# A change to a kernel

A Trainium2 kernel in raw Bass. Each change is traced through the code before it is run; then its result is given, and at the end why.

## The inputs

From the reference program:

~~~python
D_MODEL = 1024
BATCH = 1
SEQ = 256
DEPTH = 2
DEC_BATCH = 8
DEC_SEQ = 8
PAST_LEN = 1024
PAGE_SIZE = 128
N_A_LAYERS = DEPTH // 2
N_B_LAYERS = DEPTH - N_A_LAYERS
H_A = 8
DK_A = D_MODEL // (2 * H_A)
DV_A = D_MODEL // H_A
QK_W = H_A * DK_A
V_W = H_A * DV_A
IN_A_W = 2 * QK_W + 2 * V_W + 2 * H_A
CHUNK = 64
H_B = 8
HD_B = D_MODEL // H_B
QB_W = H_B * HD_B
BLOCK = 256
TOPK = 3
Q_BLOCK = 64
D_FF = 4 * D_MODEL
ALPHA = (2.0 * DEPTH) ** 0.25
BETA = (8.0 * DEPTH) ** -0.25
LN_EPS = 1e-5
F32 = jnp.float32
kernel_name = "yoco_mlstm_moba_decoder_step"
_drawn_inputs = setup_inputs
def setup_inputs(seed: int = 0) -> dict:
    key = jax.random.key(seed)
    ks = jax.random.split(key, 20)
    nrm = jax.random.normal
    n_pages = PAST_LEN // PAGE_SIZE
    n_used = DEC_BATCH * n_pages
    n_pool = (5 * n_used + 3) // 4
    page_table = jax.random.permutation(ks[0], n_pool)[:n_used].reshape(DEC_BATCH, n_pages).astype(jnp.int32)
    x_prompt = nrm(ks[1], (BATCH, SEQ, D_MODEL), F32)
    x_sample = nrm(ks[2], (DEC_BATCH, DEC_SEQ, D_MODEL), F32)
    state_C = 0.5 * nrm(ks[3], (N_A_LAYERS, DEC_BATCH, H_A, DK_A, DV_A), F32)
    state_n = nrm(ks[4], (N_A_LAYERS, DEC_BATCH, H_A, DK_A), F32)
    state_m = nrm(ks[5], (N_A_LAYERS, DEC_BATCH, H_A), F32)
    cache_k = nrm(ks[6], (n_pool, PAGE_SIZE, H_B, HD_B), F32)
    cache_v = nrm(ks[7], (n_pool, PAGE_SIZE, H_B, HD_B), F32)
    in_scale = jnp.concatenate([jnp.ones((2 * QK_W,), F32), jnp.full((V_W,), BETA, F32),
                                jnp.ones((V_W + 2 * H_A,), F32)]) * (D_MODEL ** -0.5)
    w_in_a = nrm(ks[8], (N_A_LAYERS, D_MODEL, IN_A_W), F32) * in_scale
    b_gate_a = jnp.concatenate([0.1 * nrm(ks[9], (N_A_LAYERS, H_A), F32),
                                3.0 + jax.random.uniform(ks[10], (N_A_LAYERS, H_A), F32, 0.0, 3.0)], axis=-1)
    w_out_a = nrm(ks[11], (N_A_LAYERS, V_W, D_MODEL), F32) * (V_W ** -0.5 * BETA)
    w_q_b = nrm(ks[12], (N_B_LAYERS, D_MODEL, QB_W), F32) * (D_MODEL ** -0.5)
    w_out_b = nrm(ks[13], (N_B_LAYERS, QB_W, D_MODEL), F32) * (QB_W ** -0.5 * BETA)
    kv_scale = jnp.concatenate([jnp.ones((QB_W,), F32), jnp.full((QB_W,), BETA, F32)]) * (D_MODEL ** -0.5)
    w_kv = nrm(ks[14], (D_MODEL, 2 * QB_W), F32) * kv_scale
    w_up = nrm(ks[15], (DEPTH, D_MODEL, D_FF), F32) * (D_MODEL ** -0.5)
    w_down = nrm(ks[16], (DEPTH, D_FF, D_MODEL), F32) * (D_FF ** -0.5 * BETA)
    ln_g = 1.0 + 0.02 * nrm(ks[17], (DEPTH, 2, D_MODEL), F32)
    ln_b = 0.02 * nrm(ks[18], (DEPTH, 2, D_MODEL), F32)
    return {"x_prompt": x_prompt, "x_sample": x_sample, "state_C": state_C, "state_n": state_n,
            "state_m": state_m, "cache_k": cache_k, "cache_v": cache_v, "page_table": page_table,
            "w_in_a": w_in_a, "b_gate_a": b_gate_a, "w_out_a": w_out_a, "w_q_b": w_q_b,
            "w_out_b": w_out_b, "w_kv": w_kv, "w_up": w_up, "w_down": w_down,
            "ln_g": ln_g, "ln_b": ln_b}
def setup_inputs(seed=0):
    import zlib
    import numpy as np
    out = dict(_drawn_inputs(seed))
    spreads = {}
    factors = {}
    for name, (base, spread) in spreads.items():
        noise = np.random.default_rng([zlib.crc32(name.encode()), seed]).standard_normal(out[name].shape)
        drawn = base * np.exp(spread * noise) if base else spread * noise
        out[name] = jnp.asarray(drawn.astype(out[name].dtype))
    for name, factor in factors.items():
        out[name] = (out[name] * factor).astype(out[name].dtype)
    return out
~~~

## The kernel

This version passes the check below. Parts that the changes do not touch are left out, as marked.

~~~python
import numpy as np
import concourse.bass as bass
from concourse import mybir
from contextlib import ExitStack
F32 = mybir.dt.float32
F32R = mybir.dt.float32r
I32 = mybir.dt.int32
ALU = mybir.AluOpType
ACT = mybir.ActivationFunctionType
AX = mybir.AxisListType
DM = 1024
NC8 = DM // 128
TP, TS = 256, 64
T = TP + TS
NB, LS = 8, 8
H = 8
DK = 64
PAGES = 8
PG = 128
BIG = 1.0e30
# ... lines 21 to 23 left out
Q_QK, Q_V, Q_O, Q_WOA, Q_MLP0, Q_WK, Q_WV, Q_WQ, Q_WOB, Q_MLP1, N_QUADS = 0, 1, 2, 3, 4, 12, 13, 14, 15, 16, 24
UPS = [Q_MLP0 + 2 * g for g in range(4)] + [Q_MLP1 + 2 * g for g in range(4)]
ACT_QUADS = sorted([Q_QK, Q_V, Q_O, Q_WK, Q_WV, Q_WQ] + UPS)
NT = 8 * N_QUADS
RAW, SPL = 4, 4
SLOPES = [2.0 ** -(h + 1) for h in range(H)]
def constants():
    p = np.arange(128)
    ident = np.eye(128, dtype=np.float32)
    ones = np.ones((128, 128), np.float32)
# ... lines 34 to 41 left out
    start[TP::LS] = True
    rows = np.zeros((128, 2 * T), np.float32)
    rows[:, 0:T] = np.where(start, 0, 1)
    rows[:, T:] = np.where(start, -BIG, 0)
    sel = np.zeros((128, 12 * 128), np.float32)
    for h in range(H):
        sel[h, h * 128:(h + 1) * 128] = 1
        sel[h, (8 + h // 2) * 128 + 64 * (h % 2):(8 + h // 2) * 128 + 64 * (h % 2) + 64] = 1
    d = np.zeros((128, 384), np.float32)
# ... lines 51 to 70 stand in the diff
    shape[axis] = n
    return v.to_broadcast(shape)
class Own:
    def __init__(self, eng, sem):
        self.eng, self.sem, self.n, self.shift = eng, sem, 0, 0
    def __call__(self, ins):
        self.n += 1
        ins.then_inc(self.sem, 1)
        self.eng.wait_ge(self.sem, self.shift + self.n)
def evac(t):
    q = t // 8
    mine = q in ACT_QUADS
    before = sum(1 for x in range(q) if (x in ACT_QUADS) == mine)
    return (0 if mine else 1), 8 * before + t % 8 + 1
def build(nc, x_prompt, x_sample, state_C, state_n, state_m, cache_k, cache_v, page_table,
          w_in_a, b_gate_a, w_out_a, w_q_b, w_out_b, w_kv, w_up, w_down, ln_g, ln_b,
          c_base, c_mlstm, c_sel, c_attn,
          y_prompt, y_sample, p_C, p_n, p_m, p_k, p_v, s_C, s_n, s_m, s_k_d, s_v_d):
    ctx = ExitStack()
    with ctx:
        at = [nc.sbuf_base + (-nc.sbuf_base) % 64]
        top = nc.sbuf_usable_end
        def put(name, shape, dt=F32, where=at):
            size = 4 * int(np.prod(shape[1:]))
            t = nc.alloc_sbuf_tensor_at(name, shape, dt, offset=where[0])
# ... lines 96 to 101 stand in the diff
        X = put("x", [128, NC8, T])
        XH = put("x_hi", [128, NC8, T], F32R)
        XL = put("x_lo", [128, NC8, T], F32R)
        qk_at = [at[0]]
        HH = put("h_hi", [128, NC8, T], F32R)
        HL = put("h_lo", [128, NC8, T], F32R)
        QA = put("q_attn", [128, H, T], F32, qk_at)
        KA = put("k_attn", [128, H, T], F32, qk_at)
        VT = put("v_tok", [128, 3, DM])
        FR = [put(f"fm{i}", [128, T]) for i in range(2)]
# ... lines 112 to 114 left out
        SQ = put("xx", [128, T])
        base = put("base", [128, 264])
        ident, ones, bmask = base[:, 0:128], base[:, 128:256], base[:, 256:264]
        lnT = put("ln_cols", [128, 64])
# ... lines 119 to 126 stand in the diff
        phase = at[0]
        a = [phase]
        C0 = put("C", [128, 4, NB, 128], F32, a)
        ewk = [a[0]]
# ... lines 131 to 135 left out
        WGL = put("wg_lo", [128, 8, 128], F32R, ewk)
# ... lines 137 to 155 left out
        m0 = small[:, 0:8]
        ael = small[:, 8:16]
        mnew = small[:, 16:25]
        atr = put("a_rows", [8, TS], F32, a)
# ... lines 160 to 166 stand in the diff
        PL = [put(f"p_logit{i}", [128, 384], F32, pr) for i in range(2)]
        PTt = [put(f"p_turned{i}", [128, 384], F32, pr) for i in range(2)]
        pst = put("p_stats", [128, 8 * 8], F32, pr)
        assert pr[0] <= b_[0]
        ln_at = [vreg]
        LT = [put(f"ln_t{i}", [128, 2, T], F32, ln_at) for i in range(2)]
        mu = put("ln_mu", [128, T], F32, ln_at)
        var = put("ln_var", [128, T], F32, ln_at)
# ... lines 175 to 193 stand in the diff
        s_raw = [sem(f"raw_loaded{i}") for i in range(RAW)]
        s_hi, s_lo, s_mm = sem("w_hi_split"), sem("w_lo_split"), sem("tile_done")
        s_ev = [sem("act_emptied"), sem("dve_emptied")]
        s_x, s_base, s_ml, s_gw, s_ln, s_n0, s_c0, s_at, s_tab = [
            sem(n) for n in ("x_in", "base_in", "mlstm_in", "gate_w_in", "ln_in", "n0_in", "c0_in", "attn_in", "table_in")]
        s_m0 = sem("m0_in")
        s_xt, s_xh, s_xl, s_xf = sem("x_turned"), sem("x_hi_done"), sem("x_lo_done"), sem("x_copied")
        s_lnt, s_lnc = sem("ln_turned"), sem("ln_copied")
        s_d, s_a, s_p = sem("dve_own"), sem("act_own"), sem("pool_own")
        s_gz, s_gh, s_gl, s_gp = sem("gate_zeroed"), sem("gate_hi"), sem("gate_lo"), sem("gate_done")
        s_gabs, s_gln, s_mt, s_emn, s_wsl, s_ws, s_al, s_aex = [
            sem(n) for n in ("gate_abs", "gate_log", "m_rows", "emn_rows", "ws_log", "ws_rows", "a_log", "a_rows_done")]
        s_colp, s_col = sem("cols_turned"), sem("cols_copied")
        s_bcp, s_bc = sem("pairs_cast"), sem("pairs_used")
        s_vt, s_vc = sem("v_turned"), sem("v_copied")
        s_sp, s_D, s_E, s_W = sem("mS_done"), sem("decay_log"), sem("decay_exp"), sem("weights_done")
        s_emp, s_emc, s_num, s_hg, s_hh, s_hl = [
            sem(n) for n in ("emn_cast", "emn_copied", "num_done", "gated", "h_hi_done", "h_lo_done")]
        s_kt, s_wk, s_km, s_cp, s_cadd, s_np, s_nadd = [
            sem(n) for n in ("k_tokens", "wsk_done", "wsk_masked_done", "c_product", "c_added", "n_product", "n_added")]
        s_cae = sem("c_decayed")
        s_sq = sem("relu_squared")
        s_st, s_lnp, s_var, s_rs, s_t, s_F, s_al2 = [
            sem(n) for n in ("sums_done", "stats_cast", "var_done", "rstd_guess", "centred", "ln_out", "x_scaled")]
        s_tp, s_tc, s_tv = sem("turn_done"), sem("turn_copied"), sem("v_turn_copied")
        s_to = [sem(f"turn_out{i}") for i in range(2)]
        s_pS, s_pmx, s_pex, s_pnm, s_pT, s_pTc, s_pV, s_pA = [
# ... lines 221 to 231 stand in the diff
        block = ctx.enter_context(nc.Block())
        def lhs_k(w):
            return w.rearrange("(k p) n -> p k n", p=128)
        win = w_in_a[0]
        def wsrc(u):
            q, j = u // 4, u % 4
            c = 256 * j
            w, c0 = {Q_QK: (win, 0), Q_V: (win, 1024), Q_O: (win, 2048), Q_WOA: (w_out_a[0], 0),
                     Q_WK: (w_kv, 0), Q_WV: (w_kv, 1024), Q_WQ: (w_q_b[0], 0), Q_WOB: (w_out_b[0], 0)}[q]
            return lhs_k(w[:, c0 + c:c0 + c + 256])
        @block.sync
        def _(sp):
            def load_unit(u, src, more=0):
                if isinstance(more, int) and u < RAW:
                    pass
                else:
                    sp.wait_ge(s_lo, 2 * (u - RAW) + 2 + 2 * more)
                sp.dma_start(raw[u % RAW][:, :, :], src).then_inc(s_raw[u % RAW], 16)
            sp.dma_start(base[:, :], c_base).then_inc(s_base, 16)
            sp.dma_start(VT[:, 0:2, :], x_prompt[0].rearrange("(t p) c -> p t c", p=128)).then_inc(s_x, 16)
            sp.dma_start(VT[0:64, 2, :], x_sample.rearrange("b t c -> (b t) c")).then_inc(s_x, 16)
            sp.dma_start(wgraw[:, :, :], lhs_k(win[:, 3072:3088])).then_inc(s_gw, 16)
# ... lines 254 to 262 left out
            sp.dma_start(lnN[0:32, :], ln_g.rearrange("l w (c p) -> (l w c) p", p=128)).then_inc(s_ln, 16)
            sp.dma_start(lnN[32:64, :], ln_b.rearrange("l w (c p) -> (l w c) p", p=128)).then_inc(s_ln, 16)
            sp.dma_start(n0[:, :], state_n[0].rearrange("b h k -> b (h k)")).then_inc(s_n0, 16)
            sp.dma_start(table[:, :], page_table.rearrange("b p -> (b p)").unsqueeze(0)).then_inc(s_tab, 16)
# ... lines 267 to 272 left out
            def mlp_loads(first, m):
                with sp.Fori(0, 4) as g:
                    for j in range(4):
                        load_unit(4 * first + j, lhs_k(w_up[m][:, bass.ds(g * 1024 + 256 * j, 256)]), 8 * g)
                    for j in range(4):
                        load_unit(4 * first + 4 + j,
                                  lhs_k(w_down[m][bass.ds(g * 1024, 1024), 256 * j:256 * j + 256]), 8 * g)
            mlp_loads(Q_MLP0, 0)
            for u in range(4 * Q_WK, 4 * Q_WK + 4):
                load_unit(u, wsrc(u))
# ... lines 283 to 304 stand in the diff
            mm = nc.tensor.matmul
            def dense(t, hi, lo, chunk_ready=None, turn=0, ev_shift=0, wait_ev=True):
                if wait_ev and t >= 2:
                    e, n = evac(t - 2)
                    pe.wait_ge(s_ev[e], n + ev_shift)
                pe.wait_ge(s_lo, t + 1 + 16 * turn)
                out = ps[t % 2][:, 0:T]
                for k in range(8):
# ... lines 313 to 316 left out
                    last = mm(out, WL[t % SPL][:, k, :], hi[:, k, :], start=False, stop=(k == 7))
                last.then_inc(s_mm, 1)
# ... lines 319 to 335 left out
            for k in range(8):
# ... lines 337 to 339 left out
                last = mm(ps[5][:, 0:T], WGL[:, k, :], XH[:, k, :], start=False, stop=(k == 7))
# ... lines 341 to 344 left out
            for j in range(4):
                last = nc.tensor.transpose(ps[7][:, 352 + 8 * j:360 + 8 * j], n0[:, 128 * j:128 * j + 128],
# ... lines 347 to 354 left out
            for j in range(4):
                s = sel[:, (8 + j) * 128:(9 + j) * 128]
                mm(ps[7][:, 64 + 64 * j:128 + 64 * j], s, atr[:, :], start=True, stop=True)
                last = mm(ps[7][:, 320 + 8 * j:328 + 8 * j], s, ael, start=True, stop=True)
# ... lines 359 to 404 left out
            def state_step(i):
# ... lines 406 to 420 left out
                if 4 <= i < 8:
                    j = i - 4
                    pe.wait_ge(s_km, j + 1)
                    for half in range(2):
# ... lines 425 to 427 left out
                        for bb in range(4):
                            b = 4 * half + bb
                            for h2 in range(2):
                                h = 2 * j + h2
                                last = mm(bank[64 * h2:64 * h2 + 64, 128 * bb:128 * bb + 128],
# ... lines 433 to 455 left out
            def kv_turn(i):
                n = i % 8
                if i < 8:
                    pe.wait_ge(s_ev[0], evac(8 * Q_WK + n)[1])
                    src = KA[:, n, :]
                else:
                    pe.wait_ge(s_ev[0], evac(8 * Q_WV + n)[1])
                    src = FR[n % 2]
# ... lines 464 to 479 left out
            def p_turn(h):
# ... lines 481 to 486 left out
                nc.tensor.transpose(ps[3][:, 256:384], pl[:, 256:384], ident).then_inc(s_pT, 1)
            def p_out(h):
                pe.wait_ge(s_pTc, h + 1)
                pe.wait_ge(s_tv, 8)
                if h >= 1:
                    pe.wait_ge(s_pA, h)
                c = slice(128 * h, 128 * h + 128)
                mm(ps[6][:, 0:256], VT[:, 0, c], PTt[h % 2][:, 0:256], start=True, stop=True)
                mm(ps[6][:, 128:256], VT[:, 1, c], PTt[h % 2][:, 256:384], start=False, stop=True,
                   skip_group_check=True).then_inc(s_pV, 1)
            def p_step(i):
                if 0 <= i - 2 < H:
                    p_out(i - 2)
                if 0 <= i - 1 < H:
                    p_turn(i - 1)
                if 0 <= i < H:
                    p_scores(i)
            for n in range(8):
                dense(8 * Q_WQ + n, XH, XL)
                if n == 0:
# ... lines 507 to 580 stand in the diff
            mlp(Q_MLP1, 32, 40)
            ln_stats(3)
            for n in range(8):
# ... lines 584 to 586 left out
                turn3(ps[4 + n % 2], X[:, n, :]).then_inc(s_tp, 1)
        @block.scalar
        def _(act):
# ... lines 590 to 599 left out
            def tile(t, turn=0):
                act.wait_ge(s_mm, t + 1 + 16 * turn)
                return ps[t % 2][:, 0:T]
# ... lines 603 to 690 left out
            def ln(l, last=False):
# ... lines 692 to 694 left out
                for n in range(8):
# ... lines 696 to 698 left out
                    src = LT[(n // 2) % 2][:, n % 2, :]
# ... lines 700 to 760 left out
            def p_exp(h):
# ... lines 762 to 764 left out
                A(pl[:, 128:384], pl[:, 128:384], ACT.Exp, bias=st[:, 1:2], accum_out=st[:, 3:4]).then_inc(s_pex, 1)
            def p_copy(h):
# ... lines 767 to 769 left out
                A(PTt[h % 2][:, :], ps[3][:, 0:384], ACT.Copy).then_inc(s_pTc, 1)
            def p_step(i):
                if 0 <= i - 2 < H:
                    act.wait_ge(s_pV, i - 2 + 1)
                    A(AT[:, i - 2, :], ps[6][:, 0:256], ACT.Copy).then_inc(s_pA, 1)
# ... lines 775 to 778 left out
            for n in range(8):
                t = 8 * Q_WQ + n
                A(QA[:, n, :], tile(t), ACT.Copy, scale=QSCALE).then_inc(s_ev[0], 1)
                split(t + 4)
                p_step(n - 1)
                if n == 3:
                    act.wait_ge(s_tv, 8)
                    store(p_v[0].rearrange("(t p) h d -> p t (h d)", p=128), VT[:, 0:2, :])
# ... lines 787 to 819 stand in the diff
            for n in range(8):
                split(8 * Q_WOB + n + 4)
            ln(2)
# ... lines 823 to 826 left out
            for n in range(8):
                i = 16 + n
                act.wait_ge(s_tp, i + 1)
                act.wait_ge(s_to[n % 2], 32 * 4 + 32 * (n // 2))
                A(KO[n % 2][:, 0:2, :], ps[4 + n % 2][:, 0:256].rearrange("p (t c) -> p t c", t=2), ACT.Copy)
                A(KO[n % 2][0:64, 2, :], ps[4 + n % 2][0:64, 256:384], ACT.Copy).then_inc(s_tc, 1)
                act.wait_ge(s_tc, 8 + n + 1)
                act.dma_start(y_prompt[0, :, 128 * n:128 * n + 128].rearrange("(t p) d -> p t d", p=128),
                              KO[n % 2][:, 0:2, :]).then_inc(s_to[n % 2], 16)
                act.dma_start(ys[:, 128 * n:128 * n + 128], KO[n % 2][0:64, 2, :]).then_inc(s_to[n % 2], 16)
            for i in range(2):
                act.wait_ge(s_to[i], 32 * 8)
            act.wait_ge(s_out, 16 * outs[0])
        @block.vector
        def _(dve):
# ... lines 842 to 961 left out
            def residual(t, turn=0, scale=None):
                n = t % 8
                dve.wait_ge(s_mm, t + 1 + 16 * turn)
                if scale is None:
                    ins = V.tensor_tensor(X[:, n, :], X[:, n, :], ps[t % 2][:, 0:T], ALU.add)
                else:
                    ins = V.scalar_tensor_tensor(X[:, n, :], X[:, n, :], scale, ps[t % 2][:, 0:T], ALU.mult, ALU.add)
# ... lines 969 to 1057 left out
            def p_max(h):
# ... lines 1059 to 1064 left out
                V.tensor_reduce(st[:, 1:2], pl[:, 128:384], AX.X, ALU.max, negate=True).then_inc(s_pmx, 1)
            def p_norm(h):
# ... lines 1067 to 1069 left out
                V.tensor_scalar(pl[:, 0:128], pl[:, 0:128], st[:, 4:5], None, ALU.mult).then_inc(s_pnm, 1)
                V.tensor_scalar(pl[:, 128:384], pl[:, 128:384], st[:, 5:6], None, ALU.mult).then_inc(s_pnm, 1)
            def p_step(i):
                if 0 <= i < H:
                    p_max(i)
                if 0 <= i < H:
                    p_norm(i)
            for n in range(8):
                split(8 * Q_WQ + n + 3)
                if n == 0:
# ... lines 1080 to 1145 stand in the diff
                V.tensor_tensor(XL[:, n, TP:T], AO[:, n, :], XH[:, n, TP:T].bitcast(F32), ALU.subtract)\
                    .then_inc(s_xl, 1)
            for n in range(8):
                residual(8 * Q_WOB + n)
                split(8 * Q_WOB + n + 3)
            ln(2)
            with dve.Fori(0, 3) as g:
# ... lines 1153 to 1156 left out
        def _(pool):
            G = nc.gpsimd
            own = Own(pool, s_p)
            def sums(l, q, n):
# ... lines 1161 to 1168 left out
                if n == 7:
                    G.tensor_copy(SQ[:, 0:1], A2[:, 0:1]).then_inc(s_st, 1)
            def scaled(l):
                for n in range(8):
                    pool.wait_ge(s_F, 8 * l + n + 1)
                    G.tensor_scalar(X[:, n, :], FR[n % 2][:, :], ALPHA, 1.0, ALU.mult, ALU.mult).then_inc(s_al2, 1)
            pool.wait_ge(s_num, H)
            for j in range(4):
                c = C0[:, j, :, :]
                G.tensor_tensor(c, c, bcast(aeP[:, j, :], 2, 128), ALU.mult).then_inc(s_cae, 1)
            def masked(j):
# ... lines 1180 to 1183 left out
                G.tensor_tensor(wsKm[:, :, :], bcast(wsK[0:64, 2, 128 * j:128 * j + 128], 1, NB),
                                bcast(bmask[0:64, :], 2, 128), ALU.mult).then_inc(s_km, 1)
            for n in range(8):
                sums(0, Q_WOA, n)
                if n >= 3 and n < 7:
                    masked(n - 3)
            scaled(0)
# ... lines 1191 to 1209 stand in the diff
            for n in range(8):
                sums(3, N_QUADS - 1, n)
INS = ["x_prompt", "x_sample", "state_C", "state_n", "state_m", "cache_k", "cache_v", "page_table", "w_in_a",
       "b_gate_a", "w_out_a", "w_q_b", "w_out_b", "w_kv", "w_up", "w_down", "ln_g", "ln_b"]
OUTS = [(1, TP, DM), (NB, LS, DM), (1, 1, H, DK, 128), (1, 1, H, DK), (1, 1, H), (1, TP, H, 128), (1, TP, H, 128),
        (1, NB, H, DK, 128), (1, NB, H, DK), (1, NB, H), (NB, LS, H, 128), (NB, LS, H, 128)]
# ... lines 1216 to 1225 left out
    for i, shape in enumerate(OUTS):
# ... lines 1227 to 1230 left out
~~~

## The check

Each version is built for the chip and then run in the instruction-level simulator with its race detector on. The run must end, and the outputs must be finite and agree with the reference within bounds. A version can fail by a data race, a semaphore race, a deadlock, NaN or inf, wrong values, a read of memory that it has not written, or a refusal by the build. The simulator fills memory that was never written with NaN and refuses most reads of bytes that still belong to an earlier tile.

## Change 1, to the kernel above

~~~diff
--- before.py
+++ after.py
@@ -51,20 +51,20 @@
     d[:, 0:128] = np.where(p[None, :] <= p[:, None], p[None, :] - p[:, None], -BIG)
     d[:, 128:384] = np.where(t[None, :] <= 128 + p[:, None], t[None, :] - 128 - p[:, None], -BIG)
     sl = np.array(SLOPES)
-    q = np.arange(LS)
-    dist = PAGES * PG + q[None, None, :] - (PG * np.arange(PAGES)[None, :, None] + p[:, None, None])
-    bs = -(sl[None, :, None, None] * dist[:, None]).reshape(128, 512).astype(np.float32)
-    bo = np.zeros((128, 512), np.float32)
+    key = np.tile(np.arange(PAGES * PG) - PAGES * PG, (128, 1)).astype(np.float32)
+    j, rb, rq = p // 32, p % 32 // 8, p % 8
     sb, sk = s // 8, s % 8
-    ok = (sb[:, None, None, None] == np.arange(NB)[None, None, :, None]) & (sk[:, None, None, None] <= q)
-    dd = -(sl[None, :, None, None] * (q[None, None, None, :] - sk[:, None, None, None]))
-    bo[0:64] = np.where(ok, dd, -BIG).reshape(64, 512)
-    n = np.tile(np.repeat(np.arange(4) + 1.0, LS), H)[None, :].repeat(128, 0).astype(np.float32)
+    slope = sl[4 * np.arange(2)[None, :] + j[:, None]]
+    g4 = 4 * np.arange(2)
+    ok = (sb[None, None, :] == rb[:, None, None] + g4[None, :, None]) & (sk[None, None, :] <= rq[:, None, None])
+    bo = np.where(ok[:, :, None, :], slope[:, None, :, None] * sk[None, None, None, :], -BIG)
+    bo = bo.reshape(128, 256).astype(np.float32)
+    n = np.tile(np.arange(4) + 1.0, (128, 2)).astype(np.float32)
     bm = np.zeros((128, 8), np.float32)
     bm[0:64] = (sb[:, None] == np.arange(NB)[None, :])
     base = np.concatenate([ident, ones, bm], 1)
     return {"c_base": base, "c_mlstm": np.concatenate([m, rows], 1), "c_sel": sel[0:8].copy(),
-            "c_attn": np.concatenate([d, bs, bo, n], 1)}
+            "c_attn": np.concatenate([d, key, bo, slope.astype(np.float32), n], 1)}
 def bcast(ap, axis, n):
     v = ap.unsqueeze(axis)
     shape = list(v.shape)
@@ -96,6 +96,7 @@
             where[0] += size + (-size) % 32
             assert where[0] <= top, (name, where[0], top)
             return t
+        raw2_at = at[0] + 2 * 8192
         raw = [put(f"raw{i}", [128, 8, 256]) for i in range(RAW)]
         WH = [put(f"w_hi{i}", [128, 8, 128], F32R) for i in range(SPL)]
         WL = [put(f"w_lo{i}", [128, 8, 128], F32R) for i in range(SPL)]
@@ -119,8 +120,9 @@
         bg = put("b_gate", [40, 1])
         table = put("page_table", [1, NB * PAGES], I32)
         phase_const = [at[0]]
-        cat = put("attn_tables", [128, 384 + 512 + 512 + 256])
-        dist, bias_past, bias_own, nidx = cat[:, 0:384], cat[:, 384:896], cat[0:64, 896:1408], cat[:, 1408:1664]
+        cat = put("attn_tables", [128, 384 + 1024 + 256 + 2 + 8])
+        dist, keys, bias_own = cat[:, 0:384], cat[:, 384:1408], cat[:, 1408:1664]
+        slope, nidx = cat[:, 1664:1666], cat[:, 1666:1674]
         cml = put("mlstm_tables", [128, 448 + 2 * T], F32, phase_const)
         n0 = put("n0", [8, H * DK], F32, phase_const)
         assert phase_const[0] <= at[0]
@@ -160,7 +162,10 @@
         aeP = put("ae_pairs", [128, 4, NB], F32, a)
         nout = put("n_out", [8, 512], F32, a)
         b_ = [phase]
-        Kp = [put(f"k_page{i}", [128, DM], F32, b_) for i in range(4)]
+        low = [phase]
+        b_[0] += 16384
+        raw_at = [raw2_at]
+        Kp = [put(f"k_page{i}", [128, DM], F32, raw_at) for i in range(4)]
         vreg = b_[0]
         Vp = [put(f"v_page{i}", [128, DM], F32, b_) for i in range(4)]
         pr = [vreg]
@@ -175,19 +180,23 @@
         rs = put("ln_rstd", [128, T], F32, ln_at)
         tmp = put("ln_tmp", [128, T], F32, ln_at)
         assert ln_at[0] <= b_[0]
-        KT = [put(f"k_turned{i}", [128, H, 128], F32, b_) for i in range(2)]
-        LO = put("own_logits", [64, 512], F32, b_)
-        SL = put("scores", [128, 512], F32, b_)
-        L = put("logits", [128, 512], F32, b_)
-        P = put("probs", [128, 512], F32, b_)
-        bsum = put("block_sums", [128, 256], F32, b_)[:, :]
-        eqs = put("excluded", [128, 256], F32, b_)[:, :]
-        s64 = put("small64", [128, 8 * 64], F32, b_)
-        Mx, mn, ix, Ps, rc, dg, PO, QB = [s64[:, 64 * i:64 * i + 64] for i in range(8)]
-        mcol = put("max_col", [64, 8], F32, b_)
+        b_[0] += 0
+        KT = [put(f"k_turned{i}", [128, H, 256], F32, low) for i in range(2)]
+        L = put("logits", [128, 2, PAGES * PG], F32, b_)
+        on_at = [b_[0] - 8192]
+        ON = put("o_rows", [128, 4, 2, 128], F32, on_at)
+        ko_at = [b_[0]]
+        PT = put("probs_turned", [128, 16, 128], F32, b_)
+        KO = [put(f"turned{i}", [128, 3, 128], F32, ko_at) for i in range(2)]
+        QZ = put("q_padded", [128, H, 4, 32], F32, b_)
+        PO = put("own_probs", [128, 2, 64], F32, b_)
+        PTo = put("own_turned", [64, 2, 128], F32, b_)
+        sm = put("soft_small", [128, 64], F32, b_)
+        bsum, mxb, pen, nb = sm[:, 0:8], sm[:, 8:16], sm[:, 16:24], sm[:, 24:32]
+        omx, mn, ix, m2, nbo = sm[:, 32:34], sm[:, 34:36], sm[:, 36:38], sm[:, 38:40], sm[:, 40:42]
+        acc, den, rden = sm[:, 42:52], sm[:, 52:54], sm[:, 54:56]
         AT = put("attn_prompt", [128, H, TP], F32, b_)
         AO = put("attn_sample", [128, H, TS], F32, b_)
-        KO = [put(f"turned{i}", [128, 3, 128], F32, b_) for i in range(2)]
         ps = [ctx.enter_context(nc.psum_tensor(f"ps{i}", [128, 512], F32)) for i in range(8)]
         def sem(name):
             return ctx.enter_context(nc.semaphore(name))
@@ -221,11 +230,13 @@
             sem(n) for n in ("pS_done", "p_max", "p_exp", "p_norm", "p_turn", "p_turn_copied", "p_out", "p_out_copied")]
         s_k = [sem(f"k_in{i}") for i in range(4)]
         s_v_ = [sem(f"v_in{i}") for i in range(4)]
-        s_own, s_lo_ = sem("own_scores"), sem("own_logits_done")
-        s_qb, s_ktr, s_kte, s_sc, s_sl, s_pg, s_mx, s_mtr, s_dg, s_mb, s_l3, s_pe, s_psum, s_den, s_pv, s_ao = [
-            sem(n) for n in ("q_batch", "k_turned_page", "k_copied_page", "page_scored", "scores_copied", "page_sums",
-                             "max_rows", "max_turned", "max_diag", "max_cast", "shifted", "exp_done", "prob_sums",
-                             "den_done", "page_summed", "attn_out")]
+        s_qz, s_ktr, s_sc, s_own, s_Lr, s_sm, s_ex, s_rd = [
+            sem(n) for n in ("q_padded_done", "k_turned_page", "pair_scored", "own_scored", "scores_read", "softmax_bias",
+                             "exp_done", "rden_done")]
+        s_qzz = sem("q_padded_zeroed")
+        s_kA, s_kD, s_ptt, s_ptc, s_pv, s_on, s_ot, s_ao = [
+            sem(n) for n in ("k_copied_act", "k_copied_dve", "probs_turned_n", "probs_copied", "page_summed",
+                             "o_scaled", "o_turned", "attn_out")]
         s_nm = sem("new_m")
         s_out = sem("stored")
         s_co, s_po = sem("c_stored"), sem("prompt_state_stored")
@@ -283,22 +294,37 @@
             sp.wait_ge(s_co, 16 * 8)
             sp.wait_ge(s_po, 16 * 4)
             sp.dma_start(cat[:, :], c_attn).then_inc(s_at, 16)
-            def load_k(b, p, freed=None):
-                page = sp.value_load(table[0:1, bass.ds(b * PAGES + p, 1)], min_val=0, max_val=cache_k.shape[0] - 1)
+            for u in range(4 * Q_WV, 4 * Q_WOB + 2):
+                load_unit(u, wsrc(u))
+            def load_page(cache, dst, loaded, index, freed=None):
+                page = sp.value_load(table[0:1, bass.ds(index, 1)] if not isinstance(index, int)
+                                     else table[0:1, index:index + 1], min_val=0, max_val=cache_k.shape[0] - 1)
                 if freed is not None:
-                    sp.wait_ge(s_ktr, freed)
-                sp.dma_start(Kp[p % 4][:, :], cache_k[bass.ds(page, 1)].rearrange("a t h d -> (a t) (h d)"))\
-                    .then_inc(s_k[p % 4], 16)
+                    sp.wait_ge(*freed)
+                sp.dma_start(dst[:, :], cache[bass.ds(page, 1)].rearrange("a t h d -> (a t) (h d)"))\
+                    .then_inc(loaded, 16)
+            def k_pages(first, last):
+                with sp.Fori(first // 4, last // 4) as i:
+                    for p in range(4):
+                        load_page(cache_k, Kp[p], s_k[p], 4 * i + p, (s_ktr, 4 * i + p - 3))
+            def v_pages(first, last):
+                with sp.Fori(first // 4, last // 4) as i:
+                    for p in range(4):
+                        load_page(cache_v, Vp[p], s_v_[p], 4 * i + p, (s_pv, 4 * i + p - 3))
             sp.wait_ge(s_tab, 16)
+            sp.wait_ge(s_lo, 8 * Q_WOB)
             for p in range(4):
-                load_k(0, p)
-            for u in range(4 * Q_WV, 4 * Q_WOB + 4):
+                load_page(cache_k, Kp[p], s_k[p], p)
+            sp.wait_ge(s_pA, H)
+            for p in range(4):
+                load_page(cache_v, Vp[p], s_v_[p], p)
+            k_pages(4, 36)
+            v_pages(4, 36)
+            k_pages(36, 64)
+            for u in range(4 * Q_WOB + 2, 4 * Q_WOB + 4):
+                sp.wait_ge(s_ktr, 64)
                 load_unit(u, wsrc(u))
-            for p in range(4, 8):
-                load_k(0, p, p - 4 + 1)
-            with sp.Fori(0, NB - 1) as i:
-                for p in range(8):
-                    load_k(i + 1, p, 8 * i + 8 + p - 4 + 1)
+            v_pages(36, 64)
             mlp_loads(Q_MLP1, 1)
         @block.tensor
         def _(pe):
@@ -507,74 +533,96 @@
                     kv_turn(15)
                 p_step(n - 1)
             pe.wait_ge(s_ev[0], evac(8 * Q_WQ + 7)[1])
-            for h in range(H):
-                last = mm(ps[7][0:64, 64 * h:64 * h + 64], KA[:, h, 256:320], QA[:, h, 256:320], start=True, stop=True)
-            last.then_inc(s_own, 1)
             for i in range(7, 10):
                 p_step(i)
             pe.wait_ge(s_pA, H)
-            def k_page(b, p, extra=None):
-                g = 8 * b + p
-                if p < 8:
-                    pe.wait_ge(s_k[p % 4], 16 * (2 * b + p // 4 + 1))
-                    if not (isinstance(b, int) and g < 2):
-                        pe.wait_ge(s_kte, 2 * (g - 2) + 2)
-                    for h in range(H):
-                        last = nc.tensor.transpose(ps[2 * (p % 2) + h // 4][:, 128 * (h % 4):128 * (h % 4) + 128],
-                                                   Kp[p % 4][:, 128 * h:128 * h + 128], ident)
-                    last.then_inc(s_ktr, 1)
-                if p >= 1:
-                    q = p - 1
-                    pe.wait_ge(s_kte, 2 * (g - 1) + 2)
-                    if q == 0:
-                        pe.wait_ge(s_qb, b + 1)
-                        if not isinstance(b, int):
-                            pe.wait_ge(s_sl, b)
-                    for h in range(H):
-                        last = mm(ps[4][:, 64 * h + 8 * q:64 * h + 8 * q + 8], KT[q % 2][:, h, :],
-                                  QB[:, 8 * h:8 * h + 8], start=True, stop=True)
-                    last.then_inc(s_sc, 1)
-            def page_sums(b):
-                pe.wait_ge(s_sl, b + 1)
-                mm(ps[5][:, :], ones, SL[:, :], start=True, stop=True).then_inc(s_pg, 1)
-            def max_turn(b):
-                pe.wait_ge(s_mx, b + 1)
-                nc.tensor.transpose(ps[6][:, 0:128], s64[:, 0:128], ident).then_inc(s_mtr, 1)
-            def max_cast(b):
-                pe.wait_ge(s_dg, b + 1)
-                mm(ps[6][:, 128:192], ones[0:64, :], dg[0:64, :], start=True, stop=True).then_inc(s_mb, 1)
-            def values(b):
-                pe.wait_ge(s_pe, 2 * b + 2)
-                O = ps[7]
+            def turn_page(P):
+                pe.wait_ge(s_k[P % 4], 16 * (P // 4 + 1))
+                if P >= 2:
+                    pe.wait_ge(s_kA, P - 1)
+                    pe.wait_ge(s_kD, P - 1)
                 for h in range(H):
-                    mm(O[:, 8 * h:8 * h + 8], VT[0:64, 2, 128 * h:128 * h + 128], PO[0:64, 8 * h:8 * h + 8],
-                       start=(h == 0), stop=True, skip_group_check=True)
-                pe.wait_ge(s_psum, b + 1)
-                mm(ps[6][:, 192:256], ones, Ps, start=True, stop=False)
-                mm(ps[6][:, 192:256], ones[0:64, :], PO[0:64, :], start=False, stop=True).then_inc(s_den, 1)
-                for p in range(8):
-                    pe.wait_ge(s_v_[p % 4], 16 * (2 * b + p // 4 + 1))
-                    for h in range(H):
-                        last = mm(O[:, 8 * h:8 * h + 8], Vp[p % 4][:, 128 * h:128 * h + 128],
-                                  P[:, 64 * h + 8 * p:64 * h + 8 * p + 8], start=False, stop=True,
+                    last = nc.tensor.transpose(ps[2 * (P % 2) + h // 4][:, 128 * (h % 4):128 * (h % 4) + 128],
+                                               Kp[P % 4][:, 128 * h:128 * h + 128], ident)
+                last.then_inc(s_ktr, 1)
+            def score_pair(pair):
+                G, bb, r = pair // 16, pair // 4 % 4, pair % 4
+                pe.wait_ge(s_kA, 2 * pair + 2)
+                pe.wait_ge(s_kD, 2 * pair + 2)
+                for a_ in range(2):
+                    for j in range(4):
+                        last = mm(ps[4 + 2 * a_ + r // 2][32 * j:32 * j + 32, 256 * (r % 2):256 * (r % 2) + 256],
+                                  QZ[:, 4 * a_ + j, bb, :], KT[pair % 2][:, 4 * a_ + j, :],
+                                  start=(bb == 0 and r % 2 == 0), stop=True, skip_group_check=True)
+                last.then_inc(s_sc, 1)
+            def probs_turn(G):
+                pe.wait_ge(s_kA, 32 * G + 32)
+                for a_ in range(2):
+                    for j in range(4):
+                        h = 4 * a_ + j
+                        last = mm(ps[0][32 * j:32 * j + 32, 64 * a_:64 * a_ + 64],
+                                  QA[:, h, TP + 32 * G:TP + 32 * G + 32], KA[:, h, TP:T], start=True, stop=True,
                                   skip_group_check=True)
-                    last.then_inc(s_pv, 1)
-            for p in range(9):
-                k_page(0, p)
-            with pe.Fori(0, NB - 1) as i:
-                for p in range(9):
-                    k_page(i + 1, p)
-                    if p == 0:
-                        page_sums(i)
-                    if p == 4:
-                        max_turn(i)
-                    if p == 6:
-                        max_cast(i)
-                values(i)
-            page_sums(NB - 1)
-            max_turn(NB - 1)
-            max_cast(NB - 1)
-            values(NB - 1)
+                last.then_inc(s_own, 1)
+                pe.wait_ge(s_ex, 10 * G + 2)
+                for a_ in range(2):
+                    last = nc.tensor.transpose(ps[1][0:64, 128 * a_:128 * a_ + 128], PO[:, a_, :], ident)
+                last.then_inc(s_ptt, 1)
+                for c in range(4):
+                    for i in range(4):
+                        m = 4 * c + i
+                        pe.wait_ge(s_ex, 10 * G + 2 + m // 2 + 1)
+                        if c >= 2 and i == 0:
+                            pe.wait_ge(s_ptc, 5 * G + c)
+                        last = nc.tensor.transpose(ps[4 + c % 2][:, 128 * i:128 * i + 128],
+                                                   L[:, m // 8, 128 * (m % 8):128 * (m % 8) + 128], ident)
+                    last.then_inc(s_ptt, 1)
+            def values(G):
+                def o(bb, a_, j):
+                    c = 256 * (bb % 2) + 128 * a_
+                    return ps[6 + bb // 2][32 * j:32 * j + 32, c:c + 128]
+                pe.wait_ge(s_ptc, 5 * G + 1)
+                for bb in range(4):
+                    for a_ in range(2):
+                        for j in range(4):
+                            h = 4 * a_ + j
+                            mm(o(bb, a_, j), PTo[:, a_, 32 * j:32 * j + 32], VT[0:64, 2, 128 * h:128 * h + 128],
+                               start=(bb % 2 == 0 and a_ == 0), stop=True, skip_group_check=True)
+                pe.wait_ge(s_ptc, 5 * G + 5)
+                for bb in range(4):
+                    for p in range(PAGES):
+                        P = 32 * G + 8 * bb + p
+                        pe.wait_ge(s_v_[P % 4], 16 * (P // 4 + 1))
+                        for a_ in range(2):
+                            for j in range(4):
+                                h = 4 * a_ + j
+                                last = mm(o(bb, a_, j), PT[:, 8 * a_ + p, 32 * j:32 * j + 32],
+                                          Vp[P % 4][:, 128 * h:128 * h + 128], start=False, stop=True,
+                                          skip_group_check=True)
+                        last.then_inc(s_pv, 1)
+            def out_turn(G):
+                pe.wait_ge(s_on, G + 1)
+                for bb in range(4):
+                    for a_ in range(2):
+                        last = nc.tensor.transpose(
+                            ps[6 + bb // 2][:, 256 * (bb % 2) + 128 * a_:256 * (bb % 2) + 128 * a_ + 128],
+                            ON[:, bb, a_, :], ident)
+                last.then_inc(s_ot, 1)
+            for G in range(2):
+                for pair in range(16 * G, 16 * G + 16):
+                    turn_page(2 * pair)
+                    turn_page(2 * pair + 1)
+                    if pair == 16:
+                        out_turn(0)
+                        pe.wait_ge(s_ao, 1)
+                    if pair % 16 == 1:
+                        pe.wait_ge(s_qz, G + 1)
+                    if pair % 16 >= 1:
+                        score_pair(pair - 1)
+                score_pair(16 * G + 15)
+                probs_turn(G)
+                values(G)
+            out_turn(1)
             for n in range(8):
                 dense(8 * Q_WOB + n, XH, XL, (lambda k: (s_xl, 24 + k + 1)) if n == 0 else None)
             ln_stats(2)
@@ -787,33 +835,48 @@
                     store(s_v_d.rearrange("b t h d -> (b t) (h d)"), VT[0:64, 2, :])
             for i in range(7, 10):
                 p_step(i)
-            def q_batch(b):
-                if not isinstance(b, int):
-                    act.wait_ge(s_sc, 8 * b)
-                A(QB.rearrange("p (h q) -> p h q", h=8), QA[:, :, bass.ds(TP + 8 * b, 8)], ACT.Copy).then_inc(s_qb, 1)
-            def k_copy(b, p):
-                g = 8 * b + p
-                act.wait_ge(s_ktr, g + 1)
-                if not (isinstance(b, int) and p < 2):
-                    act.wait_ge(s_sc, g - 1)
-                for half in range(2):
-                    A(KT[p % 2][:, 4 * half:4 * half + 4, :],
-                      ps[2 * (p % 2) + half][:, :].rearrange("p (h t) -> p h t", h=4), ACT.Copy).then_inc(s_kte, 1)
-            def probs(b):
-                act.wait_ge(s_l3, 2 * b + 2)
-                A(P[:, :], L[:, :], ACT.Exp).then_inc(s_pe, 1)
-                A(PO[0:64, :], PO[0:64, :], ACT.Exp).then_inc(s_pe, 1)
-            q_batch(0)
-            for p in range(8):
-                k_copy(0, p)
-            with act.Fori(0, NB - 1) as i:
-                for p in range(8):
-                    k_copy(i + 1, p)
-                    if p == 0:
-                        q_batch(i + 1)
-                probs(i)
-            probs(NB - 1)
-            act.wait_ge(s_ao, NB)
+            def q_lay(G):
+                if G == 0:
+                    act.wait_ge(s_qzz, 1)
+                else:
+                    act.wait_ge(s_sc, 16 * G)
+                for bb in range(4):
+                    ins = A(QZ[:, :, bb, 8 * bb:8 * bb + 8],
+                            QA[:, :, TP + 32 * G + 8 * bb:TP + 32 * G + 8 * bb + 8], ACT.Copy)
+                ins.then_inc(s_qz, 1)
+            def k_copy(P):
+                act.wait_ge(s_ktr, P + 1)
+                if P >= 4:
+                    act.wait_ge(s_sc, P // 2 - 1)
+                A(KT[P // 2 % 2][:, 0:4, 128 * (P % 2):128 * (P % 2) + 128],
+                  ps[2 * (P % 2)][:, :].rearrange("p (h t) -> p h t", h=4), ACT.Copy).then_inc(s_kA, 1)
+            def exps(G):
+                act.wait_ge(s_sm, G + 1)
+                for a_ in range(2):
+                    A(PO[:, a_, :], PO[:, a_, :], ACT.Exp, bias=nbo[:, a_:a_ + 1],
+                      accum_out=acc[:, 5 * a_ + 4:5 * a_ + 5]).then_inc(s_ex, 1)
+                for m in range(8):
+                    a_, n = m // 4, m % 4
+                    c = L[:, a_, 256 * n:256 * n + 256]
+                    A(c, c, ACT.Exp, bias=nb[:, m:m + 1], accum_out=acc[:, 5 * a_ + n:5 * a_ + n + 1])\
+                        .then_inc(s_ex, 1)
+            def out_copy(G):
+                act.wait_ge(s_ot, G + 1)
+                for bb in range(4):
+                    b = 4 * G + bb
+                    src = ps[6 + bb // 2][:, 256 * (bb % 2):256 * (bb % 2) + 256]\
+                        .rearrange("p (h r) -> p h r", h=8)[:, :, 8 * bb:8 * bb + 8]
+                    ins = A(AO[:, :, 8 * b:8 * b + 8], src, ACT.Copy)
+                ins.then_inc(s_ao, 1)
+            for G in range(2):
+                q_lay(G)
+                for P in range(32 * G, 32 * G + 32):
+                    k_copy(P)
+                    if P == 33:
+                        out_copy(0)
+                exps(G)
+            out_copy(1)
+            act.wait_ge(s_ao, 2)
             for n in range(8):
                 A(XH[:, n, 0:TP], AT[:, n, :], ACT.Copy)
                 A(XH[:, n, TP:T], AO[:, n, :], ACT.Copy).then_inc(s_xh, 1)
@@ -1080,66 +1143,60 @@
                     dve.wait_ge(s_tp, 16)
                     v_copy(7, s_tv, ps[5])
                 p_step(n - 1)
-            dve.wait_ge(s_own, 1)
-            V.tensor_tensor(LO[:, :], ps[7][0:64, :], bias_own, ALU.add).then_inc(s_lo_, 1)
             for i in range(7, 10):
                 p_step(i)
-            dve.wait_ge(s_lo_, 1)
-            LINKS = 11
-            def own_logits(b):
-                return LO[:, :].rearrange("p (h b q) -> p h b q", h=8, b=8)[:, :, bass.ds(b, 1), :]\
-                    if not isinstance(b, int) else LO[:, :].rearrange("p (h b q) -> p h b q", h=8, b=8)[:, :, b:b + 1, :]
-            def chain(b, own_at):
-                own.n, own.shift = own_at, (LINKS * b if not isinstance(b, int) else LINKS * b)
-                hnq = "p (h n q) -> p h n q"
-                v4 = lambda x: x.rearrange("p (h a q) -> p h a q", h=8, q=8)
-                h1q = lambda x: x.rearrange("p (h a q) -> p h a q", h=8, a=1)
-                dve.wait_ge(s_sc, 8 * b + 8)
-                V.tensor_copy(SL[:, :], ps[4][:, :]).then_inc(s_sl, 1)
-                dve.wait_ge(s_sl, b + 1)
-                V.tensor_tensor(L[:, :], SL[:, :], bias_past, ALU.add)
-                dve.wait_ge(s_pg, b + 1)
-                own(V.tensor_reduce(bsum.rearrange("p (m q) -> p m q", q=8),
-                                    ps[5][:, :].rearrange("p (m t q) -> p m q t", t=2, q=8), AX.X, ALU.add))
-                own(V.tensor_reduce(mn.rearrange("p (h q) -> p h q", h=8),
-                                    bsum.rearrange("p (h n q) -> p h q n", h=8, n=4), AX.X, ALU.min))
-                own(V.tensor_tensor(v4(eqs), v4(bsum), h1q(mn).to_broadcast([128, 8, 4, 8]), ALU.is_le))
-                own(V.tensor_tensor(eqs, eqs, nidx, ALU.mult))
-                own(V.tensor_reduce(ix.rearrange("p (h q) -> p h q", h=8),
-                                    eqs.rearrange("p (h n q) -> p h q n", h=8, n=4), AX.X, ALU.max))
-                own(V.tensor_tensor(v4(eqs), v4(nidx), h1q(ix).to_broadcast([128, 8, 4, 8]), ALU.is_equal))
-                for t in range(2):
-                    half = L[:, :].rearrange("p (m t q) -> p m t q", t=2, q=8)[:, :, t, :]
-                    ins = V.scalar_tensor_tensor(half, eqs.rearrange("p (m q) -> p m q", q=8), -BIG, half,
-                                                 ALU.mult, ALU.add)
-                own(ins)
-                own(V.tensor_reduce(Mx.rearrange("p (h q) -> p h q", h=8),
-                                    L[:, :].rearrange("p (h a q) -> p h q a", h=8, q=8), AX.X, ALU.max))
-                V.tensor_tensor(h1q(Mx[0:64, :]), h1q(Mx[0:64, :]), own_logits(b), ALU.max).then_inc(s_mx, 1)
-                dve.wait_ge(s_mtr, b + 1)
-                own(V.tensor_reduce(mcol[:, 0:1], ps[6][0:64, 0:128], AX.X, ALU.max))
-                V.tensor_scalar(dg[0:64, :], ident[0:64, 0:64], mcol[:, 0:1], None, ALU.mult).then_inc(s_dg, 1)
-                dve.wait_ge(s_mb, b + 1)
-                mb = ps[6][:, 128:192]
-                V.tensor_tensor(v4(L[:, :]), v4(L[:, :]), h1q(mb).to_broadcast([128, 8, 8, 8]), ALU.subtract)\
-                    .then_inc(s_l3, 1)
-                V.tensor_tensor(h1q(PO[0:64, :]), own_logits(b), h1q(mb[0:64, :]), ALU.subtract).then_inc(s_l3, 1)
-                dve.wait_ge(s_pe, 2 * b + 2)
-                V.tensor_reduce(Ps.rearrange("p (h q) -> p h q", h=8),
-                                P[:, :].rearrange("p (h a q) -> p h q a", h=8, q=8), AX.X, ALU.add).then_inc(s_psum, 1)
-                dve.wait_ge(s_den, b + 1)
-                own(V.reciprocal(rc, ps[6][:, 192:256]))
-                dve.wait_ge(s_pv, 8 * b + 8)
-                dst = AO[:, :, :].rearrange("p h (b q) -> p h b q", q=8)
-                dst = dst[:, :, b:b + 1, :] if isinstance(b, int) else dst[:, :, bass.ds(b, 1), :]
-                own(V.tensor_tensor(dst, h1q(ps[7][:, 0:64]), h1q(rc), ALU.mult))
-            before = own.n
-            with dve.Fori(0, NB - 1) as i:
-                chain(i, before)
-                assert own.n - before == LINKS, own.n - before
-            chain(NB - 1, before)
-            V.tensor_copy(mcol[:, 1:2], mcol[:, 0:1]).then_inc(s_ao, NB)
-            own.n, own.shift = before + LINKS * NB, 0
+            V.memset(QZ[:, :, :, :], 0.0).then_inc(s_qzz, 1)
+            def k_copy(P):
+                dve.wait_ge(s_ktr, P + 1)
+                if P >= 4:
+                    dve.wait_ge(s_sc, P // 2 - 1)
+                V.tensor_copy(KT[P // 2 % 2][:, 4:8, 128 * (P % 2):128 * (P % 2) + 128],
+                              ps[2 * (P % 2) + 1][:, :].rearrange("p (h t) -> p h t", h=4)).then_inc(s_kD, 1)
+            def softmax(G):
+                dve.wait_ge(s_sc, 16 * G + 16)
+                for c in range(4):
+                    V.tensor_reduce(bsum[:, 2 * c:2 * c + 2], ps[4 + c][:, :].rearrange("p (n k) -> p n k", n=2),
+                                    AX.X, ALU.add)
+                    V.scalar_tensor_tensor(L[:, c // 2, 512 * (c % 2):512 * (c % 2) + 512],
+                                           keys[:, 512 * (c % 2):512 * (c % 2) + 512], slope[:, c // 2:c // 2 + 1],
+                                           ps[4 + c][:, :], ALU.mult, ALU.add)
+                dve.wait_ge(s_own, G + 1)
+                own(V.tensor_tensor(PO[:, :, :].rearrange("p a k -> p (a k)"), ps[0][:, 0:128],
+                                    bias_own[:, 128 * G:128 * G + 128], ALU.add))
+                an_ = "p (a n) -> p a n"
+                V.tensor_reduce(mxb, L[:, :, :].rearrange("p a (n k) -> p (a n) k", n=4), AX.X, ALU.max)
+                V.tensor_reduce(omx, PO[:, :, :], AX.X, ALU.max)
+                own(V.tensor_reduce(mn, bsum.rearrange(an_, a=2), AX.X, ALU.min))
+                own(V.tensor_tensor(pen.rearrange(an_, a=2), bsum.rearrange(an_, a=2), bcast(mn, 2, 4), ALU.is_le))
+                own(V.tensor_tensor(pen, pen, nidx, ALU.mult))
+                own(V.tensor_reduce(ix, pen.rearrange(an_, a=2), AX.X, ALU.max))
+                own(V.tensor_tensor(pen.rearrange(an_, a=2), nidx.rearrange(an_, a=2), bcast(ix, 2, 4), ALU.is_equal))
+                own(V.tensor_scalar(pen, pen, -BIG, None, ALU.mult))
+                own(V.tensor_tensor(mxb, mxb, pen, ALU.add))
+                own(V.tensor_reduce(m2, mxb.rearrange(an_, a=2), AX.X, ALU.max))
+                own(V.tensor_tensor(m2, m2, omx, ALU.max))
+                V.tensor_scalar(nbo, m2, -1.0, None, ALU.mult)
+                V.tensor_tensor(nb.rearrange(an_, a=2), pen.rearrange(an_, a=2), bcast(m2, 2, 4), ALU.subtract)\
+                    .then_inc(s_sm, 1)
+                dve.wait_ge(s_ptt, 5 * G + 1)
+                V.tensor_copy(PTo[:, :, :], ps[1][0:64, 0:256].rearrange("p (a r) -> p a r", a=2)).then_inc(s_ptc, 1)
+                for c in range(4):
+                    dve.wait_ge(s_ptt, 5 * G + c + 2)
+                    V.tensor_copy(PT[:, 4 * c:4 * c + 4, :], ps[4 + c % 2][:, :].rearrange("p (m r) -> p m r", m=4))\
+                        .then_inc(s_ptc, 1)
+                own(V.tensor_reduce(den, acc.rearrange("p (a n) -> p a n", a=2), AX.X, ALU.add))
+                own(V.reciprocal(rden, den))
+                dve.wait_ge(s_pv, 32 * G + 32)
+                for c in range(4):
+                    bb, a_ = 2 * (c // 2), c % 2
+                    ins = V.tensor_scalar(ON[:, bb:bb + 2, a_, :],
+                                          ps[6 + c // 2][:, :].rearrange("p (b a d) -> p b a d", b=2, a=2)[:, :, a_, :],
+                                          rden[:, a_:a_ + 1], None, ALU.mult)
+                ins.then_inc(s_on, 1)
+            for G in range(2):
+                for P in range(32 * G, 32 * G + 32):
+                    k_copy(P)
+                softmax(G)
             for n in range(8):
                 dve.wait_ge(s_xh, 8 * 3 + n + 1)
                 V.tensor_tensor(XL[:, n, 0:TP], AT[:, n, :], XH[:, n, 0:TP].bitcast(F32), ALU.subtract)
@@ -1191,19 +1248,6 @@
             for n in range(8):
                 sums(1, Q_WK - 1, n)
             scaled(1)
-            pool.wait_ge(s_tab, 16)
-            pool.wait_ge(s_pA, H)
-            def load_v(b, p, freed=None):
-                page = pool.value_load(table[0:1, bass.ds(b * PAGES + p, 1)], min_val=0, max_val=cache_v.shape[0] - 1)
-                if freed is not None:
-                    pool.wait_ge(s_pv, freed)
-                pool.dma_start(Vp[p % 4][:, :], cache_v[bass.ds(page, 1)].rearrange("a t h d -> (a t) (h d)"))\
-                    .then_inc(s_v_[p % 4], 16)
-            for p in range(8):
-                load_v(0, p, p - 3 if p >= 4 else None)
-            with pool.Fori(0, NB - 1) as i:
-                for p in range(8):
-                    load_v(i + 1, p, 8 * i + 8 + p - 3)
             for n in range(8):
                 sums(2, Q_WOB, n)
             scaled(2)
~~~

### Trace

1. Hunks in diff order.
- `constants`: `bs`, `bo` and `n` become `key` (1024 columns), `bo` (256), `slope` (2) and `n` (8), for rows p = 32j + 8·batch + query.
- `raw2_at` marks raw[2..3]. `cat` goes from 1664 to 1674 columns.
- `Kp` moves over raw[2..3]; `KT` takes `low`, the old Kp bytes.
- New or moved buffers: `L`, `ON` inside L, `PT`, `KO` at PT's start, `QZ`, `PO`, `PTo`, `sm`.
- Semaphores are replaced.
- SP loads both K and V pages; units 62 and 63 are loaded late.
- PE is rewritten with `turn_page`, `score_pair`, `probs_turn`, `values` and `out_turn`.
- ACT gets `q_lay`, half of the K copies, `exps` and `out_copy`.
- DVE gets the `QZ` memset, the other K copies and `softmax`.
- Pool loses its V loads, along with its waits on s_tab, s_pA and s_pv.

2. Constants. `ok` is [128,2,64]. `bo` broadcasts to [128,2,2,64], then 256 columns as G, a, key, matching `bias_own[:, 128*G:128*G+128]`. Dropping slope·q from both the past and own terms shifts each row uniformly, so softmax is unchanged. Head 4a+j and `slope[:, a]` agree.

3. Space from `phase`: KT 2×8192 = 16384; Vp to 32768; L to 40960; PT to 49152; QZ to 53248; PO, PTo and sm (512+1024+256) to 55040; AT to 63232; AO to 65280. The old layout ended at 66592 with KO. `cat` grows by about 64 bytes. It fits.

4. Kp over raw[2..3]: could a split still be reading? `sp.wait_ge(s_lo, 8 * Q_WOB)` is 120 tiles, which is units 0 to 59. Units 60 and 61 sit in raw[0] and raw[1]. DVE's Q_WQ loop splits through tile 122, so the wait is met. Units 62 and 63 wait for `s_ktr` 64, the last Kp read. Closed.

5. SP order, is there a cycle? K page 35 needs s_ktr 32, which G=0 provides. V page 35 needs s_pv 32, from `values(0)`, which needs only V 0 to 31. K page 36 needs s_ktr 33, and pages 32 to 35 are already loaded. V pages 36 to 63 then feed `values(1)`. Units 62 and 63 are needed only after attention. No cycle. Each page slot has its own semaphore, and a slot is refilled only after its consumer, so the thresholds 16·(P//4+1) are unambiguous.
The waits removed from Pool return on SP as `sp.wait_ge(s_tab, 16)`, `sp.wait_ge(s_pA, H)` and the `s_pv` argument.

6. K turns. Page P writes banks 0,1 or 2,3 after `s_kA` and `s_kD` reach P−1, so page P−2 is copied. P=4 copies into KT[0] after s_sc 1, and pair 0 is scored in the pair=1 iteration. P=34 waits for s_sc 16. P=63 waits for s_sc 30. These hold.

7. Scores. Pair r=0 starts each quadrant of banks 4 and 6. r=1 uses the other 256 columns, where the written-bits are clear. r=2,3 use banks 5 and 7. Later batches add only their own padded rows, because `V.memset(QZ..., 0.0)` is ordered before `q_lay` by `s_qzz`. For G=1, `q_lay` waits for s_sc 16, and PE waits for s_qz 2 before pair 16. Partition starts 0, 32, 64 and 96 are the column tiles the Trainium skill allows.

8. Softmax dependencies. `s_ex` adds 10 per group, and m=15 waits for 10G+10. Bank reuse at c=2 waits for s_ptc 5G+2, which is PTo plus copy 0; c=3 waits for 5G+3. The `acc` read follows s_ptt 5G+5, which follows every exp. `nb` gives the excluded block −BIG. STT takes one PSUM tensor and one from SBUF. These are legal and ordered.

9. Values. Banks 6 and 7 start at bb%2==0, a=0; the other column ranges then find clear bits. PT index 8a+p matches L chunk m. `ON` overwrites L only after s_pv 32G+32, later than every L transpose. `out_turn(0)` precedes pair 16's scores, and PE waits for s_ao 1 before refilling banks 6 and 7. ACT reaches `out_copy(0)` after copy 33, whose turns come before `out_turn(0)` on PE. No deadlock.

10. `KO` and `PT`: `ko_at = [b_[0]]` precedes `PT`, and `KO` uses `ko_at`. So KO[0..1], 2×1536 bytes, are the first 3072 bytes of PT, i.e. PT[:, 0:6, :]. `PT` is first written by `V.tensor_copy(PT[:, 4 * c:4 * c + 4, :], ...)`, with c=0 covering 2048 bytes and c=1 the next. KO was already in use: the final code's `act.wait_ge(s_to[n % 2], 32 * 4 + 32 * (n // 2))` shows four earlier users of each KO buffer, two DMAs of 16 each, and `s_tc` 8+n+1 confirms eight earlier copies. These are the turned K rows being stored.
Question: what orders the last two of these stores (n=6,7) before DVE's PT copies?

11. DVE waits in `k_copy` and `softmax` before those copies are s_ktr, s_sc, s_own, s_ptt and its own semaphore. Following s_ptt back: PE waits on s_ex, ACT on s_sm and s_ktr, SP on s_tab, s_lo, s_pA, s_co and s_po. None is s_to. The printed reader that needs s_to at 128 is the final y loop, long after PT is written. Reuse inside the K stores can require at most 96 per buffer, since the user before the last is the one waited for. The act lines for the K copies are left out, so their exact waits cannot be read. Nothing in the earlier layout needed 128 there, because KO had its own bytes.

12. Could queue order help? The Trainium skill's DMA page says completion is not FIFO per issuing engine and that only the full count means landed. The final `s_out` wait is also later. Elapsed time between the stores and softmax is long, but it is no ordering. The DMA reads of KO[0] and KO[1] for n=6,7 stay unordered with DVE's writes to PT[:, 0:4] and PT[:, 4:8].

13. The reverse direction, final KO writes after PT reads, is ordered through s_ot and s_ao. Vp over `PL` and `PTt` is guarded by s_pA. KT over C0 follows SP's s_co wait through s_k and s_ktr. What early KO writes now overlay in the `a` region lies partly in lines left out.

14. Weighing: numbers, banks, page slots and queue order hold. The one fault found is KO aliased onto PT with no wait for the last K stores, met in `softmax(0)`. Values would probably come out right in time, but a race detector should object. The forecast is a data race, the doubt being a possible s_to wait in unseen act lines.

Verdict before the run: it fails with a data race (chance of passing: 27 in 100).

### Result

The version failed with a data race.

~~~text
RaceCondition: Single-core race (core 0)
WRITE(probs_turned_140) without proper synchronization with prior op READ(turned0_141) that updates turn_out0 to 128, but this WRITE only waited on turn_out0 >= 96. The prior op is SDMA packets on HWDGE queue of Activation (qActDynamicHW) engines 0,1,2,3,4,5,6,7,8,9,10,11,12,13,14,15 (#27 on engine 0).
Prior Instruction I-6640 : ACT DMACopy out=[dt.float32@out_10_dram_set+768:[[1024, 64], [1, 128]]] in=[dt.float32@turned0_141_set+256:[[384, 64], [1, 128]]] queue=qActDynamicHW mode=Copy oob_is_err=True cce_op=AluOpType.bypass single_packet=False ant_dge_precooked=False  update:S[turn_out0]+=16
Current Instruction I-8337 : DVE TensorCopy wait:S[probs_turned_n]>=2 out=[dt.float32@probs_turned_140_set:[[2048, 128], [1, 512]]] in=[dt.float32@ps4_set:[[512, 128], [1, 512]]]  update:S[probs_copied]++1
~~~

## Trying a fix

Steps 10 to 12 found it: I-8337 is the c=0 write of `PT`, I-6640 the n=6 sample store reading `KO[0]`. That store raises turn_out0 to 128; the write's waits prove only 96. `KO[1]`, partly under the same write, needs turn_out1 at 128 too.

~~~diff
--- before.py
+++ after.py
@@ -1179,4 +1179,7 @@
                 V.tensor_tensor(nb.rearrange(an_, a=2), pen.rearrange(an_, a=2), bcast(m2, 2, 4), ALU.subtract)\
                     .then_inc(s_sm, 1)
+                if G == 0:
+                    for i in range(2):
+                        dve.wait_ge(s_to[i], 32 * 4)
                 dve.wait_ge(s_ptt, 5 * G + 1)
                 V.tensor_copy(PTo[:, :, :], ps[1][0:64, 0:256].rearrange("p (a r) -> p a r", a=2)).then_inc(s_ptc, 1)
~~~

Four uses of each buffer, two stores of 16, make 128, so both waits cover every early read before `PT` is written. The stores need nothing from `softmax`, so no cycle forms. The next increments, from the y stores, follow `s_on`, `s_ot` and `s_ao`, hence the waits. No space changes. The remaining risk is a later fault in `values`, `ON`, the output copies or the second group, which the run had not reached. Chance of passing: 83 in 100.

The patched version passed the check.

The run confirms the two counts of 128 and found nothing further in `values`, `ON`, the output copies or the second group; the patched version was not run on a chip. It cures the fault and keeps the whole change. It orders slightly more than it must: the `PTo` copy, which shares no byte with `KO`, also waits. ACT could wait instead, before `exps(0)`; that was not run. The wait on `s_to[1]` was not tested alone.

## Why change 1 failed

On a DMA's own semaphore, only its full increment shows that it has finished with its bytes, so a wait for buffer reuse, one use short, does not free the buffer for another tile. The rule is on the Trainium skill's DMA page. Before the change `KO` had its own bytes after `AO`. A chip has the same unordered read and write, so a late store could send PT data to DRAM; whether timing ever allows it is not run.

The trace in hindsight. The forecast was right, and steps 10 to 12 decided it. Step 11 rested partly on left-out ACT lines and inferred "at most 96 per buffer"; the message confirms that count for `KO[0]`. For `KO[1]` the same count is likely, but no message names it. The doubt left in step 13, early KO writes over the `a` region, raised no report in the patched version, which keeps the same layout.

To carry over. When a buffer that DMAs read is moved onto another tile's bytes, check that the new tile's first writes on those bytes are ordered, by their own wait or through other engines, after the full count of the last DMA there, since the buffer's own reuse waits can stop one use short.
